# Skewed SBUF placement of the matmul operands (u_hi, w_hi/w_lo, forms, xs) and 64-byte alignment of the overlaid regions

A Trainium2 kernel in raw Bass, reviewed for correctness before it was run.

## The reference

~~~python
import jax, jax.numpy as jnp
from jax import lax
import numpy as np
D_MODEL = 2048
BATCH = 1
SEQ = 512
DEPTH = 1
PLE_DIM = 256
D_FF = 4 * D_MODEL
MIX_WIDTH = D_MODEL
HG_WIDTH = MIX_WIDTH // 2
HG_HEAD_DIM = 128
HG_HEADS = HG_WIDTH // HG_HEAD_DIM
GLA_WIDTH = MIX_WIDTH - HG_WIDTH
GLA_HEADS = 4
GLA_DV = GLA_WIDTH // GLA_HEADS
GLA_DK = GLA_DV // 2
GLA_KEY_WIDTH = GLA_HEADS * GLA_DK
GLA_GATE_RANK = 16
GLA_GATE_NORM = 16.0
CONV_WIDTH = 4
CHUNK = 64
EPS = 1e-6
SPLIT_POINTS = (
    HG_WIDTH,
    2 * HG_WIDTH,
    3 * HG_WIDTH,
    4 * HG_WIDTH,
    4 * HG_WIDTH + GLA_KEY_WIDTH,
    4 * HG_WIDTH + 2 * GLA_KEY_WIDTH,
    4 * HG_WIDTH + 2 * GLA_KEY_WIDTH + GLA_WIDTH,
    4 * HG_WIDTH + 2 * GLA_KEY_WIDTH + 2 * GLA_WIDTH,
)
IN_WIDTH = 4 * HG_WIDTH + 2 * GLA_KEY_WIDTH + 2 * GLA_WIDTH + GLA_GATE_RANK
CONV_CH = 2 * GLA_KEY_WIDTH + GLA_WIDTH
kernel_name = "hgrn2_gla_parallel_hybrid"
def rmsnorm(x, g):
    xf = x.astype(jnp.float32)
    y = xf * lax.rsqrt(jnp.mean(xf * xf, axis=-1, keepdims=True) + EPS)
    return (y * g.astype(jnp.float32)).astype(x.dtype)
def head_rmsnorm(o, g):
    B, S, H, dv = o.shape
    y = o * lax.rsqrt(jnp.mean(o * o, axis=-1, keepdims=True) + EPS)
    return (y * g.astype(jnp.float32).reshape(H, dv)).reshape(B, S, H * dv)
def causal_short_conv(x, w):
    S = x.shape[1]
    xp = jnp.pad(x, ((0, 0), (CONV_WIDTH - 1, 0), (0, 0)))
    return sum(xp[:, j:j + S] * w[j] for j in range(CONV_WIDTH))
def chunked_gated_recurrence(q, k, v, log_a):
    B, S, H, dk = q.shape
    dv = v.shape[-1]
    n = S // CHUNK
    def to_chunks(t):
        return t.astype(jnp.float32).reshape(B, n, CHUNK, H, t.shape[-1]).transpose(1, 0, 3, 2, 4)
    qc, kc, vc, ac = to_chunks(q), to_chunks(k), to_chunks(v), to_chunks(log_a)
    causal = jnp.tril(jnp.ones((CHUNK, CHUNK), dtype=bool))[:, :, None]
    def step(state, inp):
        qi, ki, vi, ai = inp
        b = jnp.cumsum(ai, axis=2)
        diff = b[:, :, :, None, :] - b[:, :, None, :, :]
        decay = jnp.exp(jnp.where(causal, diff, -jnp.inf))
        scores = jnp.einsum('bhtc,bhsc,bhtsc->bhts', qi, ki, decay)
        o_intra = jnp.einsum('bhts,bhsv->bhtv', scores, vi)
        o_inter = jnp.einsum('bhtc,bhcv->bhtv', qi * jnp.exp(b), state)
        b_last = b[:, :, -1:, :]
        k_dec = ki * jnp.exp(b_last - b)
        new_state = jnp.exp(b_last[:, :, 0, :])[..., None] * state + jnp.einsum('bhsc,bhsv->bhcv', k_dec, vi)
        return new_state, o_intra + o_inter
    state0 = jnp.zeros((B, H, dk, dv), jnp.float32)
    _, o = lax.scan(step, state0, (qc, kc, vc, ac))
    return o.transpose(1, 0, 3, 2, 4).reshape(B, S, H, dv)
def setup_inputs(seed: int = 0) -> dict:
    key = jax.random.key(seed)
    ks = jax.random.split(key, 24)
    f32 = jnp.float32
    def nrm(k, shape, scale):
        return jax.random.normal(k, shape, f32) * scale
    def gain(k, shape):
        return 1.0 + 0.02 * jax.random.normal(k, shape, f32)
    return {
        "x": nrm(ks[0], (BATCH, SEQ, D_MODEL), 1.0),
        "p": nrm(ks[1], (DEPTH, BATCH, SEQ, PLE_DIM), 1.0),
        "g_mix": gain(ks[2], (DEPTH, D_MODEL)),
        "w_in": nrm(ks[3], (DEPTH, D_MODEL, IN_WIDTH), D_MODEL ** -0.5),
        "lb_logits": nrm(ks[4], (DEPTH, HG_WIDTH), 1.0),
        "g_hg_norm": gain(ks[5], (DEPTH, HG_WIDTH)),
        "conv_w": nrm(ks[6], (DEPTH, CONV_WIDTH, CONV_CH), CONV_WIDTH ** -0.5),
        "w_gla_gate": nrm(ks[7], (DEPTH, GLA_GATE_RANK, GLA_KEY_WIDTH), GLA_GATE_RANK ** -0.5),
        "b_gla_gate": nrm(ks[8], (DEPTH, GLA_KEY_WIDTH), 0.1),
        "g_gla_norm": gain(ks[9], (DEPTH, GLA_WIDTH)),
        "w_out": nrm(ks[10], (DEPTH, MIX_WIDTH, D_MODEL), MIX_WIDTH ** -0.5),
        "g_mlp": gain(ks[11], (DEPTH, D_MODEL)),
        "w_up": nrm(ks[12], (DEPTH, D_MODEL, D_FF), D_MODEL ** -0.5),
        "w_down": nrm(ks[13], (DEPTH, D_FF, D_MODEL), D_FF ** -0.5),
        "g_ple": gain(ks[14], (DEPTH, D_MODEL)),
        "w_pg": nrm(ks[15], (DEPTH, D_MODEL, D_MODEL), D_MODEL ** -0.5),
        "w_pp": nrm(ks[16], (DEPTH, PLE_DIM, D_MODEL), PLE_DIM ** -0.5),
        "g_final": gain(ks[17], (D_MODEL,)),
    }
def reference(x, p, g_mix, w_in, lb_logits, g_hg_norm, conv_w, w_gla_gate, b_gla_gate,
              g_gla_norm, w_out, g_mlp, w_up, w_down, g_ple, w_pg, w_pp, g_final):
    f32 = jnp.float32
    B, S, _ = x.shape
    lb_cum = jnp.cumsum(jax.nn.softmax(lb_logits.astype(f32), axis=0), axis=0)
    h = x
    for l in range(DEPTH):
        u = rmsnorm(h, g_mix[l])
        z = u @ w_in[l]
        hq, hf, hi, hg, gq, gk, gv, gr, ga = jnp.split(z, SPLIT_POINTS, axis=-1)
        lb = lb_cum[l] - lb_cum[0]
        log_f = jnp.logaddexp(jnp.log(lb), jnp.log1p(-lb) + jax.nn.log_sigmoid(hf.astype(f32)))
        k_h = -jnp.expm1(log_f)
        hs = (B, S, HG_HEADS, HG_HEAD_DIM)
        o_h = chunked_gated_recurrence(hq.reshape(hs), k_h.reshape(hs), hi.reshape(hs), log_f.reshape(hs))
        y_h = head_rmsnorm(o_h, g_hg_norm[l]) * jax.nn.silu(hg.astype(f32))
        qkv = jax.nn.silu(causal_short_conv(jnp.concatenate([gq, gk, gv], axis=-1), conv_w[l]))
        cq, ck, cv = jnp.split(qkv, (GLA_KEY_WIDTH, 2 * GLA_KEY_WIDTH), axis=-1)
        log_alpha = jax.nn.log_sigmoid((ga @ w_gla_gate[l] + b_gla_gate[l]).astype(f32)) / GLA_GATE_NORM
        ks_ = (B, S, GLA_HEADS, GLA_DK)
        o_g = chunked_gated_recurrence((cq * GLA_DK ** -0.5).reshape(ks_), ck.reshape(ks_),
                                       cv.reshape(B, S, GLA_HEADS, GLA_DV), log_alpha.reshape(ks_))
        y_g = head_rmsnorm(o_g, g_gla_norm[l]) * jax.nn.silu(gr.astype(f32))
        y = jnp.concatenate([y_h, y_g], axis=-1).astype(h.dtype)
        h = h + y @ w_out[l]
        m = rmsnorm(h, g_mlp[l]) @ w_up[l]
        h = h + jnp.square(jax.nn.relu(m)) @ w_down[l]
        gate = jax.nn.sigmoid(rmsnorm(h, g_ple[l]) @ w_pg[l])
        h = h + gate * (p[l] @ w_pp[l])
    return rmsnorm(h, g_final)
_drawn_inputs = setup_inputs
def setup_inputs(seed=0):
    import zlib
    import numpy as np
    out = dict(_drawn_inputs(seed))
    spreads = {}
    factors = {'g_mix': 2.698,
     'g_hg_norm': 88.39,
     'w_gla_gate': 4.88,
     'b_gla_gate': 41.476,
     'g_gla_norm': 93.001,
     'g_mlp': 11.916,
     'g_ple': 200.0,
     'g_final': 22.337,
     'p': 8.0,
     'w_pg': 8.0,
     'w_pp': 8.0}
    for name, (base, spread) in spreads.items():
        noise = np.random.default_rng([zlib.crc32(name.encode()), seed]).standard_normal(out[name].shape)
        drawn = base * np.exp(spread * noise) if base else spread * noise
        out[name] = __import__('jax').numpy.asarray(drawn.astype(out[name].dtype))
    for name, factor in factors.items():
        out[name] = (out[name] * factor).astype(out[name].dtype)
    return out
~~~

## The kernel before

This version passed the check below.

Parts that the change does not touch are left out, as marked.

~~~python
import math
from contextlib import ExitStack
import concourse.bass as bass
from concourse import mybir
F32 = mybir.dt.float32
F32R = mybir.dt.float32r
BF16 = mybir.dt.bfloat16
U8 = mybir.dt.uint8
ALU = mybir.AluOpType
ACT = mybir.ActivationFunctionType
ds = bass.ds
P = 128
S = 512
NT = S // P
D = 2048
KT = D // P
HG_HEADS, GLA_HEADS = 8, 4
HEADS = HG_HEADS + GLA_HEADS
HG_W = HG_HEADS * P
GLA_KW = GLA_HEADS * P
GLA_W = GLA_HEADS * 2 * P
RANK = 16
IN_W = 4 * HG_W + 2 * GLA_KW + 2 * GLA_W + RANK
FF = 4 * D
PLE = 256
EPS = 1e-6
GATE_NORM = 16.0
CONV = 4
LEVELS = 7
EXP_MAX = 85.0
LN_SHIFT = 62
LN_MAX = 41.0
EARLY = 3
LAG = 8
SPLIT = 8
PARTS = 4
PART_AT = {1: (0, 0), 4: (0, 1), 6: (0, 2), 8: (1, 0), 9: (0, 3), 10: (1, 1), 12: (1, 2), 14: (1, 3)}
BEHIND = 6
FIRST_BANK = 6
AFTER = 3
ALPHA_AT = 10
COL_Q, COL_F, COL_I, COL_G = 0, HG_W, 2 * HG_W, 3 * HG_W
COL_GQ = 4 * HG_W
COL_GK = COL_GQ + GLA_KW
COL_GV = COL_GK + GLA_KW
COL_GR = COL_GV + GLA_W
COL_CODE = IN_W - P
HG_UNITS, GLA_UNITS = 4, 6
U_HG = 0
U_CODE = U_HG + HG_UNITS * HG_HEADS
U_GLA = U_CODE + 1
U_OUT = U_GLA + GLA_UNITS * GLA_HEADS
U_MLP = U_OUT + KT
CH = 8
PAIRS = CH // 2
CHUNKS = FF // P // CH
UPS = CHUNKS * CH
U_DOWN = U_MLP + UPS
OUT_BANKS = ((1, 0, 6, 7), (2, 3, 4, 5))
OUT_QUADS = KT // 4
HALF = S // 2
GROUPS = 2 * CHUNKS
PRODUCTS = 7
HUS = 2 * PRODUCTS
GATES = GROUPS * HUS
GATE_HUS = 9
ROUNDS = ((0, (0, 1, 2, 3)), (1, (0, 1, 2, 3)), (2, (0, 1, 2, 3)), (3, (0, 1)), (3, (2, 3)))
LAST = len(ROUNDS) - 1
QUADS = (0, 8, 4, 12)
FORM_AT = (0, 1, 3, 4, 5, 2, 6)
FORM_A11, FORM_A12, FORM_SUMS = 0, 1, 3
UP_PAIRS = UPS // 2
UP_SLOTS = PRODUCTS * UP_PAIRS
TSUM_AT = (0, 1, 2, 3, 0, 1, 2, 0)
V_CONV, V_MIX, V_MLP, V_PLE, V_FINAL = 0, 64, 80, 96, 112
W_HG, W_GLA, W_LB, W_BG = 0, 8, 16, 24
N_VEC2 = 28
Y_EARLY = 2
SIG_V, SIG_A = 4, 3
POOL_STEPS = 9 + 6 * LEVELS + 4 + 1
LEVEL_AT = [(3, 0), (3, 256), (4, 0), (4, 256), (5, 0), (5, 256), (6, 0)]
# ... lines 82 to 84 left out
        self.h = h
        self.H = HG_HEADS + h if self.gla else h
        self.vt = 2 if self.gla else 1
        self.units = GLA_UNITS if self.gla else HG_UNITS
        self.late = 5 if self.gla else 4
    def before(self, per_hg, per_gla):
        return per_hg * HG_HEADS + per_gla * self.h if self.gla else per_hg * self.h
    def sigmoid(self, what, j=0):
        if self.gla:
            return 2 * HG_HEADS + GLA_UNITS * self.h + (4 if what == "gate" else 0) + j
        return 2 * self.h + (1 if what == "gate" else 0)
    def operands(self):
        return self.sigmoid("conv", 1) if self.gla else self.sigmoid("key")
    def unit(self, j):
        return Unit(U_GLA + j, GLA_UNITS, self.h) if self.gla else Unit(U_HG + j, HG_UNITS, self.h)
class Unit:
    def __init__(self, first, per=0, i=0):
        self.first, self.per, self.i = first, per, i
        self.u = first + per * i
        self.slot = first % 2
        self.turn = first // 2 + per // 2 * i
    def next(self):
        return Unit(self.first + 1, self.per, self.i)
def build(nc, x, p, g_mix, w_in, lb_logits, g_hg_norm, conv_w, w_gla_gate, b_gla_gate, g_gla_norm,
          w_out, g_mlp, w_up, w_down, g_ple, w_pg, w_pp, g_final, out):
    x_tok = x[0].rearrange("(t q) d -> q t d", q=P)
    p_tok = p[0, 0].rearrange("(t q) d -> q t d", q=P)
    out_tok = out[0].rearrange("(t q) d -> q t d", q=P)
    w_in_k = w_in[0].rearrange("(k q) n -> q k n", q=P)
    w_out_k = w_out[0].rearrange("(k q) n -> q k n", q=P)
    w_up_k = w_up[0].rearrange("(k q) n -> q k n", q=P)
    w_down_k = w_down[0].rearrange("(k q) n -> q k n", q=P)
    w_pg_k = w_pg[0].rearrange("(k q) n -> q k n", q=P)
    w_pp_k = w_pp[0].rearrange("(k q) n -> q k n", q=P)
    h_dram = nc.dram_tensor("h_scratch", (4, P, 4, S), F32, kind="Internal").ap()
    forms_dram = nc.dram_tensor("forms_scratch", (CHUNKS, 2 * PRODUCTS, P, PAIRS, HALF), F32, kind="Internal").ap()
    ctx = ExitStack()
    with ctx:
        def sb(name, shape, dt=F32, stack=None):
            return (stack or ctx).enter_context(nc.sbuf_tensor(name, shape, dt))
        def sem(name):
            return ctx.enter_context(nc.semaphore(name))
        def tile(t, i):
            return t[:, ds(i, 1), :].rearrange("q o s -> q (o s)")
        region0 = -(-nc.sbuf_base // 64) * 64
        u_hi = sb("u_hi", [P, KT, S], F32R)
        u_lo = sb("u_lo", [P, KT, S], F32R)
        w_raw = sb("w_raw", [P, 2, D])
        w_hi = sb("w_hi", [P, 2, D], F32R)
        w_lo = sb("w_lo", [P, 2, D], F32R)
        ident = sb("ident", [P, P])
        ones = sb("ones", [P, P])
        vec1 = sb("vec1", [P, P])
        vec2 = sb("vec2", [P, N_VEC2])
        lb_e = sb("lb_e", [P, HG_HEADS])
        lb_r = sb("lb_r", [P, HG_HEADS])
        lb = sb("lb", [P, HG_HEADS])
        minus_one_plus_lb = sb("minus_one_plus_lb", [P, HG_HEADS])
        one_col = sb("one_col", [P, 1])
        ln_scale_col = sb("ln_scale_col", [P, 1])
        ln_shift_col = sb("ln_shift_col", [P, 1])
        x_sum = sb("x_sum", [P, NT * NT])
        x_rs = sb("x_rs", [P, 3, NT])
        rs_u = sb("rs_u", [P, S])
        reg1, reg2 = ExitStack(), ExitStack()
        region1 = nc.sbuf_base
        y = sb("y", [P, KT, S], stack=reg1)
        inverse = y[:, KT - 2, :]
        code = y[:, KT - 1, :]
        w_gate = y[:, KT - 3, :]
        x_in = y[:, :, :].rearrange("q (t c) s -> q t (c s)", t=NT)
        def mx(name, shape, dt=F32):
            return sb(name, shape, dt, reg2)
        zf = mx("zf", [P, S])
        zq = mx("zq", [P, S])
        zv = mx("zv", [P, 2, S])
        kk = mx("kk", [P, S])
        b = mx("b", [P, S])
        tmp = mx("tmp", [P, 3, S])
        kl = mx("kl", [P, 4, 256])
        kk_back = mx("kk_back", [P, NT // 2, P])
        kd_back = mx("kd_back", [P, P])
        zv_back = mx("zv_back", [P, 2, NT // 2, P])
        ql = mx("ql", [P, 4, 256])
        conv_in = mx("conv_in", [P, CONV - 1 + S])
        masks = mx("masks", [P, LEVELS, 256], U8)
        mask_diag = mx("mask_diag", [P, S], U8)
        scan_mask = mx("scan_mask", [P, S], BF16)
        zg = mx("zg", [P, 2, S])
        ez = mx("ez", [P, S])
        norm = mx("norm", [P, 3, S])
        A = mx("A", [P, NT * S])
        V = mx("V", [P, NT, 2 * P])
        decay01 = mx("decay01", [P, 1])
        w_gate_h = mx("w_gate_h", [P, P])
        x_square = zg[:, 0, :]
        x_rs_diag = norm[:, 2, :]
        rows1 = norm[:, 0, 0:P]
        rows2 = norm[:, 1, 0:P]
        mask_f = V[:, 0:2, :].rearrange("q a c -> q (a c)")
        reg2.close()
        reg1.close()
        def at(name, offset, shape, dt=F32):
            return nc.alloc_sbuf_tensor_at(name, shape, dt, offset=offset)
        h = at("h", region1 + KT * D, [P, KT, S])
        region2 = region1 + 2 * KT * D
        araw = at("araw", region2, [P, 4, S])
        ring = at("ring", region1 + 4 * D, [P, 3, D])
        sums = at("sums", region2 + 11 * D, [P, 4, HALF])
        stage = at("stage", region2 + 4 * D, [P, PRODUCTS, 2, HALF], F32R)
        tok = at("tok", region2 + 13 * D, [P, 3, NT])
        rs_neg = at("rs_neg", region2 + 13 * D + 64, [P, NT])
        rs_mlp = at("rs_mlp", region2 + 13 * D + 128, [P, 2, NT])
        forms = at("forms", region0, [P, PRODUCTS, 2, 4 * HALF], F32R)
        xs = at("xs", region0, [P, 2, 4, 2, 2, 2, HALF], F32R)
        xd = at("xd", region1, [P, 2, KT // 2, 2, HALF], F32R)
        x11 = at("x11", region1 + KT * D, [P, KT // 2, 2, HALF], F32R)
        raw2 = at("raw2", region1 + KT * D + 8 * D, [P, 2, D])
        tsum = at("tsum", region2 + 4 * D, [P, 4, 4, HALF])
        up_s3 = at("up_s3", region2 + 11 * D, [P, KT // 2, P])
        minus_a = rs_u[:, 0:HALF]
        x1 = at("x1", region1, [P, 4, S], F32R)
        x2 = at("x2", region2, [P, 12, S], F32R)
        x3 = at("x3", region0, [P, 16, S], F32R)
        out_row0 = at("out_row0", region1, [P, D])
        out_rows = at("out_rows", region2, [P, 3, D])
        gate_e = at("gate_e", region0 + 16 * D, [P, NT, S])
        gate_inv = at("gate_inv", region0 + 20 * D, [P, 2, S])
        pp = at("pp", region0 + 22 * D, [P, NT, S])
        g_out = at("g_out", region0 + 26 * D, [P, D])
        squares = at("squares", region0 + 30 * D, [P, S])
        p_in = at("p_in", region0 + 32 * D, [P, NT, PLE])
        pp_raw = at("pp_raw", region0 + 34 * D, [P, 2, S])
        p_hi = at("p_hi", region0 + 36 * D, [P, 2, S], F32R)
        p_lo = at("p_lo", region0 + 38 * D, [P, 2, S], F32R)
        bank = [ctx.enter_context(nc.psum_tensor(f"bank{i}", [P, S], F32)) for i in range(8)]
        rows_landed, gate_landed, p_landed = sem("rows_landed"), sem("gate_landed"), sem("p_landed")
        w11_landed, w12_landed, w21_landed, w22_landed = (
            sem("w11_landed"), sem("w12_landed"), sem("w21_landed"), sem("w22_landed"))
        form_landed = [sem(f"form_landed{j}") for j in range(PRODUCTS)]
        pg_landed = [sem(f"pg_landed{i}") for i in range(3)]
        pp_landed, g_landed, form_stored = sem("pp_landed"), sem("g_landed"), sem("form_stored")
        x_landed = [sem(f"x_landed{c}") for c in range(NT)]
        h_landed = sem("h_landed")
        out_stored = sem("out_stored")
        raw_landed = [sem("raw_landed0"), sem("raw_landed1")]
        mix_landed = sem("mix_landed")
        first_landed = [sem(f"first_landed{j}") for j in range(PARTS - 1)]
        first_hi, first_lo = sem("first_hi"), sem("first_lo")
        pool_step, vec_ps, vec_ready, lb_step, lb_exp = (
            sem("pool_step"), sem("vec_ps"), sem("vec_ready"), sem("lb_step"), sem("lb_exp"))
        w_hi_ready, w_lo_ready = sem("w_hi_ready"), sem("w_lo_ready")
        z_done, z_evac = sem("z_done"), sem("z_evac")
        u_hi_ready, u_lo_ready = sem("u_hi_ready"), sem("u_lo_ready")
        y_lo_ready = sem("y_lo_ready")
        u_read = sem("u_read")
        xT_ps = sem("xT_ps")
        x_squared, x_stat_step, x_stat_act = sem("x_squared"), sem("x_stat_step"), sem("x_stat_act")
        diag_ready, last_squared = sem("diag_ready"), sem("last_squared")
        stat_ps = sem("stat_ps")
# ... lines 245 to 307 left out
            engine.dma_start(rows1[V_MIX:V_MIX + KT, :], g_mix[0].rearrange("(c q) -> c q", q=P)).then_inc(mix_landed, 16)
        def load_rows(engine):
            groups = [(rows2, at, n, g.rearrange("(c q) -> c q", q=P))
                      for at, n, g in ((W_LB, 8, lb_logits[0]), (W_HG, 8, g_hg_norm[0]), (W_GLA, 8, g_gla_norm[0]),
                                       (W_BG, 4, b_gla_gate[0]))]
            groups += [(rows1, V_CONV, 64, conv_w[0].rearrange("j (c q) -> (j c) q", q=P))]
            groups += [(rows1, at, KT, g.rearrange("(c q) -> c q", q=P))
                       for at, g in ((V_MLP, g_mlp[0]), (V_PLE, g_ple[0]), (V_FINAL, g_final))]
            for rows, at, n, src in groups:
                engine.dma_start(rows[at:at + n, :], src).then_inc(rows_landed, 16)
        def part_cols(j):
            return slice(j * D // PARTS, (j + 1) * D // PARTS)
        def group(G):
            return G // 2, G % 2
        def w_half(s):
            at = (s + 2) % 4
            return slice(at % 2 * 4 * HALF, (at % 2 + 1) * 4 * HALF), at // 2
        def hi_half(s):
            cols, at = w_half(s)
            return w_hi[:, at, cols]
        def lo_half(s):
            cols, at = w_half(s)
            return w_lo[:, at, cols]
        def r11(G):
            return ring[:, 0, :] if G else w_raw[:, 0, :]
        def r12(G):
            return ring[:, 1, :]
        def r21(G):
            return w_raw[:, 1, :]
        def r22(G):
            return w_raw[:, 0, :] if G % 2 else ring[:, 2, :]
        def r5(G):
            return ring[:, 2, :] if G % 2 else w_raw[:, 0, :] if G else raw2[:, 1, :]
        def raw_up(p, u):
            return raw2[:, u, :] if p % 2 else w_raw[:, 1 - u, :]
        def block_up(p, f, k):
            return raw_up(p, f).rearrange("q (i b m) -> q i b m", b=2, m=P)[:, :, k, :]
        def source_up(p, j):
            return (block_up(p, 0, 0), block_up(p, 0, 1), block_up(p, 0, 0), up_s3[:, :, :], block_up(p, 1, 0),
                    block_up(p, 1, 1), block_up(p, 0, 1))[j]
        def form_up(j, i, lo):
            if j == 0:
                return x11[:, i, lo, :]
            if j in (1, 6):
                return xd[:, 1 if j == 1 else 0, i, lo, :]
            return xs[:, (j - 2) // 2, i // 2, j % 2, i % 2, lo, :]
        def x_sum_form(i, lo):
            return xs[:, :, i // 2, :, i % 2, lo, :]
        def x_sum_of(i):
            return tsum[:, TSUM_AT[i], :, :].rearrange("q (a b) s -> q a b s", a=2)
        def blocks_of_x(i):
            first, second = araw[:, 2 * (i % 2), :], araw[:, 2 * (i % 2) + 1, :]
            return first[:, 0:HALF], first[:, HALF:S], second[:, 0:HALF], second[:, HALF:S]
        def blocks_of_a(p):
            return araw[:, 2 * p % 4, :], araw[:, (2 * p + 1) % 4, :]
        def part(t, i):
            return t[:, i * 4 * HALF:(i + 1) * 4 * HALF]
        def block_of_h(b, t):
            return h[:, 4 * b:4 * b + 4, t * P:(t + 1) * P]
        def by_tile(ps):
            return ps.rearrange("q (k c) -> q k c", c=P)
        def turn_tile(n):
            return QUADS[n // 4] + n % 4
        def xg(n, lo):
            if n < 2:
                return x1[:, 2 * n + lo, :]
            if n < 8:
                return x2[:, 2 * n + lo - 4, :]
            return x3[:, 2 * (n - 8) + lo, :]
        def quad(q, i):
            return w_pg_k[:, QUADS[i]:QUADS[i] + 4, q * S:(q + 1) * S]
        def round_of(q, t):
            return q + (q == NT - 1 and t >= 2)
        def gate_clamped(q, t):
            return 5 * NT * q + ((1, 2, 7, 12) if q < NT - 1 else (1, 2, 11, 16))[t]
        def gate_added(q, t):
            return 5 * NT * q + ((6, 11, 16, 20) if q < NT - 1 else (6, 10, 15, 20))[t]
        def out_row(t):
            return out_rows[:, t - 1, :] if t else out_row0[:, :]
        def round_done(q, t):
            return sum(len(tiles) - 1 for _, tiles in ROUNDS[:round_of(q, t)]) + ROUNDS[round_of(q, t)][1].index(t) + 1
        def h_tile(k, t):
            return h[:, k, t * P:(t + 1) * P]
        def turn_bank(n):
            return bank[2 + n % 4 if n < 8 else (1, 0, 6, 7, 6, 7, 1, 3)[n - 8]]
        def place_in(r, pos):
            return pos if pos < 4 else pos - 1
        def half_unit_of(r, pos):
            z = place_in(r, pos)
            return (z + 4) % 8 if r == LAST - 1 else z
        def quad_of(r, pos):
            return NT * r + (place_in(r, pos) // 2 if r < LAST else place_in(r, pos) // 2 - 2)
        def split_of(r, pos):
# ... lines 401 to 405 left out
        def _(sp):
# ... lines 407 to 418 left out
            def load_out(n):
                q, i = n // OUT_QUADS, n % OUT_QUADS
                load(Unit(U_OUT + n), w_out_k[:, 4 * i:4 * i + 4, q * S:(q + 1) * S], 4)
            first = Head("hg", 0)
            def load_part(j):
                k, n = j * KT // PARTS, KT // PARTS
# ... lines 425 to 433 left out
            load_x(2)
            load_hg(first, 1)
            load_x(3)
            load_hg(first, 2)
            load_hg(first, 3)
            sp.wait_ge(gate_zeroed, 1)
            for rows in (P - RANK, P - 2 * RANK):
# ... lines 441 to 471 left out
            def load_form(c, j):
                f = FORM_AT[j]
                sp.wait_ge(form_stored, 16 * PAIRS * (c + 1))
                sp.dma_start(forms[:, f, :, :].rearrange("q l (k s) -> q l k s", k=PAIRS).bitcast(F32),
                             forms_dram[c, 2 * f:2 * f + 2].rearrange("l q k s -> q l k s")).then_inc(form_landed[j], 16)
            def load_down(dst, G, row, col, landed):
# ... lines 478 to 498 left out
            for p in range(2, UP_PAIRS):
                sp.wait_ge(up_lo_ready, PRODUCTS * (p - 2) + 6)
                load_up(p, 1)
                sp.wait_ge(up_lo_ready, PRODUCTS * (p - 2) + 7)
                load_up(p, 0)
                if p >= 3:
                    store_forms(p - 3)
            last_pair = PRODUCTS * (UP_PAIRS - 1)
            sp.wait_ge(up_lo_ready, last_pair - 1)
            load_down(r11(0), 0, 0, 0, w11_landed)
# ... lines 509 to 538 left out
            for G in range(GROUPS):
# ... lines 540 to 567 left out
                if G == 0:
                    load_h(3)
                for j in range(4, PRODUCTS):
                    next_form(j)
            sp.wait_ge(half_lo, GATES)
# ... lines 573 to 668 left out
        def _(act):
            load_mix(act)
            act.preload_act_table_set("natural_log_exp_and_others")
            def split_hi(unit, done):
                if not isinstance(done, int) or done > 0:
                    act.wait_ge(z_done, done)
                act.wait_ge(raw_landed[unit.slot], 16 * unit.turn + 16)
                act.activation(w_hi[:, unit.slot, :], w_raw[:, unit.slot, :], ACT.Copy).then_inc(w_hi_ready, 1)
            def rms_ln_exp(buf, step, count, done, n):
                act.wait_ge(step, count)
# ... lines 679 to 790 left out
            def part_hi(u, j):
                if u == 0 and j < PARTS - 1:
                    act.wait_ge(first_landed[j], 16)
                else:
                    act.wait_ge(raw_landed[u], 16)
                act.activation(w_hi[:, u, part_cols(j)], w_raw[:, u, part_cols(j)], ACT.Copy)\
                    .then_inc(first_hi if j < PARTS - 1 else w_hi_ready, 1)
            def square_x(n):
# ... lines 799 to 805 left out
            for k in range(KT):
                if k in PART_AT:
                    part_hi(*PART_AT[k])
                act.wait_ge(xT_ps, k + 1)
                act.activation(u_hi[:, k, :], bank[2 + k % 6][:, :], ACT.Identity,
                               scale=vec1[:, V_MIX + k:V_MIX + k + 1]).then_inc(u_hi_ready, 1)
                if k == 9:
# ... lines 813 to 829 left out
            def split_y(tiles):
                for k in tiles:
                    act.activation(u_hi[:, k, :], y[:, k, :], ACT.Copy).then_inc(u_hi_ready, 1)
            def split_y_read(tiles):
                for k in tiles:
# ... lines 835 to 884 left out
            def up_hi(s):
                p, j = s // PRODUCTS, s % PRODUCTS
                if s < 4:
                    act.wait_ge(z_done, U_OUT + KT - 1 + s // 2)
# ... lines 889 to 939 left out
            def forms_hi(p, sums_too=True):
                a = araw[:, 2 * p % 4, :], araw[:, (2 * p + 1) % 4, :]
                act.wait_ge(a_ready, 2 * p + 2)
                if p:
                    act.wait_ge(form_stored, 16 * p)
                act.activation(stage[:, FORM_A11, 0, :], a[0][:, 0:HALF], ACT.Copy).then_inc(form_hi, 1)
                act.activation(stage[:, FORM_A12:FORM_A12 + 2, 0, :], a[1].rearrange("q (r s) -> q r s", r=2), ACT.Copy)\
                    .then_inc(form_hi, 1)
                act.wait_ge(sum_step, 3 * p + 3)
                act.activation(stage[:, FORM_SUMS:, 0, :], sums[:, :, :], ACT.Copy).then_inc(form_hi, 1)
            def copy_up(p, dst, bk, sign, kind=ACT.Copy):
                act.activation(dst, bank[bk + p % 2][:, 0:HALF], kind, scale=sign).then_inc(up_copied, 1)
            def last_copy(p):
                act.wait_ge(up_done, PRODUCTS * p + 7)
                copy_up(p, blocks_of_a(p)[0][:, HALF:S], 0, -1.0, ACT.Relu)
            def square_up(p):
                a1, a2 = blocks_of_a(p)
                act.wait_ge(up_added, 3 * p + 1)
                act.activation(a1[:, 0:HALF], a1[:, 0:HALF], ACT.Relu).then_inc(up_relu, 1)
                act.wait_ge(up_copied, 5 * p + 5)
                act.wait_ge(up_relu, 2 * p + 1)
# ... lines 961 to 965 left out
            def copies(p, j):
                a1, a2 = blocks_of_a(p)
                if j in (1, 3, 4, 5):
                    act.wait_ge(up_done, PRODUCTS * p + j)
                if j == 1:
                    if p >= 2:
                        act.wait_ge(form_lo, p - 1)
                    else:
                        act.wait_ge(xs_sum, KT // 2 - 1 + p)
                        act.wait_ge(xd_ready, KT // 2 - 1 + p)
                        act.wait_ge(x22_ready, KT // 2 - 1 + p)
                    copy_up(p, a1[:, 0:HALF], 0, 1.0)
                    if p == 0:
                        x_sums_hi(7)
                if j == 3:
                    copy_up(p, a2[:, 0:HALF], 0, 1.0)
                if j == 4:
                    copy_up(p, a2[:, HALF:S], 4, -1.0)
                if j == 5:
                    if p:
# ... lines 986 to 1013 left out
            for s in range(UP_SLOTS):
                p, j = s // PRODUCTS, s % PRODUCTS
                if j == 0 and p:
                    last_copy(p - 1)
# ... lines 1018 to 1180 left out
        def _(v):
            def split_lo(unit):
                v.wait_ge(w_hi_ready, unit.u + 1)
                if isinstance(unit.u, int) and unit.u == U_CODE:
                    hi = w_hi[:, unit.slot, :].rearrange("q (k c) -> q k c", c=P)
                    raw = w_raw[:, unit.slot, :].rearrange("q (k c) -> q k c", c=P)
                    v.tensor_tensor(hi[:, :, P - 2 * RANK:P - RANK], raw[:, :, P - RANK:P],
                                    hi[:, :, P - RANK:P].bitcast(F32), ALU.subtract).then_inc(w_lo_ready, 1)
                    return
                v.tensor_tensor(w_lo[:, unit.slot, :], w_raw[:, unit.slot, :],
                                w_hi[:, unit.slot, :].bitcast(F32), ALU.subtract).then_inc(w_lo_ready, 1)
            def evacuate(unit, dst, bk=None):
                v.wait_ge(z_done, unit.u + 1)
# ... lines 1194 to 1284 left out
            def difference(hd, lv):
                L = LEVELS * hd.H
# ... lines 1287 to 1299 left out
            def level_products(hd, levels):
                for lv in levels:
                    L = LEVELS * hd.H + lv
# ... lines 1303 to 1471 left out
            def part_lo(u, j):
# ... lines 1473 to 1475 left out
                else:
                    v.wait_ge(w_hi_ready, u + 1)
                v.tensor_tensor(w_lo[:, u, part_cols(j)], w_raw[:, u, part_cols(j)],
                                w_hi[:, u, part_cols(j)].bitcast(F32), ALU.subtract)\
                    .then_inc(first_lo if j < PARTS - 1 else w_lo_ready, 1)
            v.wait_ge(vec_ps, 1)
            v.tensor_copy(vec1[:, V_MIX:V_MIX + KT], bank[1][:, S - KT:S]).then_inc(vec_ready, 1)
            logit = vec2[:, W_LB:W_LB + HG_HEADS]
            for k in range(KT):
# ... lines 1485 to 1487 left out
                v.scalar_tensor_tensor(out=u_lo[:, k, :], in0=bank[2 + k % 6][:, :],
                                       scalar=vec1[:, V_MIX + k:V_MIX + k + 1],
                                       in1=u_hi[:, k, :].bitcast(F32), op0=ALU.mult,
                                       op1=ALU.subtract).then_inc(u_lo_ready, 1)
                if k == 6:
# ... lines 1493 to 1531 left out
            def split_y(tiles):
                for k in tiles:
                    v.wait_ge(u_hi_ready, KT + k + 1)
                    v.tensor_tensor(u_lo[:, k, :], y[:, k, :], u_hi[:, k, :].bitcast(F32), ALU.subtract)\
                        .then_inc(y_lo_ready, 1)
            iteration(last, Head("gla", GLA_HEADS - 2), lambda: split_y(range(Y_EARLY)),
# ... lines 1538 to 1582 left out
            def up_lo(s):
                p, j = s // PRODUCTS, s % PRODUCTS
                v.wait_ge(up_hi_ready, s + 1)
                v.tensor_tensor(by_tile(lo_half(s)), source_up(p, j), by_tile(hi_half(s).bitcast(F32)), ALU.subtract)                    .then_inc(up_lo_ready, 1)
            def up_sum_3(p):
# ... lines 1588 to 1593 left out
                if p:
                    v.wait_ge(up_lo_ready, PRODUCTS * (p - 1) + 4)
                v.tensor_tensor(up_s3[:, :, :], block_up(p, 0, 0), block_up(p, 1, 0), ALU.subtract).then_inc(up_sum, 1)
            def up_sum_1(p):
                v.wait_ge(up_sum, 4 * p + 1)
                v.tensor_tensor(block_up(p, 1, 0), block_up(p, 1, 1), block_up(p, 1, 0), ALU.subtract).then_inc(up_sum, 1)
            def up_sum_2(p):
                v.wait_ge(up_sum, 4 * p + 2)
                v.wait_ge(up_lo_ready, PRODUCTS * p + 1)
                v.scalar_tensor_tensor(out=block_up(p, 0, 0), in0=block_up(p, 1, 0), scalar=-1.0, in1=block_up(p, 0, 0),
                                       op0=ALU.mult, op1=ALU.subtract).then_inc(up_sum, 1)
            def up_sum_4(p):
                v.wait_ge(up_sum, 4 * p + 3)
                v.wait_ge(up_lo_ready, PRODUCTS * p + 2)
                v.scalar_tensor_tensor(out=block_up(p, 0, 1), in0=block_up(p, 0, 0), scalar=-1.0, in1=block_up(p, 0, 1),
                                       op0=ALU.mult, op1=ALU.subtract).then_inc(up_sum, 1)
# ... lines 1610 to 1650 left out
            up_sum_4(0)
            def row_sum(first, n, step, at):
                sums_of = x_sum[:, :].rearrange("q (a t) -> q a t", t=NT)[:, :, first:first + n]
                for i, width in enumerate((2, 1)):
                    if i:
# ... lines 1656 to 1658 left out
                v.wait_ge(step, at + 2)
            def row_mean(buf, first, n, step, at):
                row_sum(first, n, step, at)
                mean_square(buf, x_sum[:, first:first + n], D, step)
            def mlp_mean():
                v.wait_ge(mix_squared, NT * NT)
# ... lines 1665 to 1671 left out
            def forms_sum(p):
                a1, a2 = araw[:, 2 * p % 4, :], araw[:, (2 * p + 1) % 4, :]
                a11, a21, a12, a22 = a1[:, 0:HALF], a1[:, HALF:S], a2[:, 0:HALF], a2[:, HALF:S]
                ns2, s3, s1, s4 = (sums[:, i, :] for i in range(4))
                v.wait_ge(a_ready, 2 * p + 2)
                if p:
                    v.wait_ge(form_lo, p)
                if p < UP_PAIRS - 1:
                    v.wait_ge(up_lo_ready, PRODUCTS * (p + 1) + 4)
                v.tensor_tensor(s1, a22, a21, ALU.subtract).then_inc(sum_step, 1)
                v.tensor_tensor(s3, a11, a21, ALU.subtract)
# ... lines 1683 to 1688 left out
            def forms_lo(p):
                a1, a2 = araw[:, 2 * p % 4, :], araw[:, (2 * p + 1) % 4, :]
                v.wait_ge(form_hi, 3 * p + 1)
                v.tensor_tensor(stage[:, FORM_A11, 1, :], a1[:, 0:HALF], stage[:, FORM_A11, 0, :].bitcast(F32), ALU.subtract)
                v.wait_ge(form_hi, 3 * p + 2)
                v.tensor_tensor(stage[:, FORM_A12:FORM_A12 + 2, 1, :], a2.rearrange("q (r s) -> q r s", r=2),
# ... lines 1695 to 1725 left out
            def add_products(u):
                j = u % PRODUCTS
                A = 2 if u // PRODUCTS % 2 == 0 else 0
                bk = (A, 4, A, 6, A, 6, A)[j]
                sign = (0, 0, 0, 1, 1, 0, 1)[j]
                rows, cols = ((0, 0), (0, 0), (1, 0), (1, 1), (1, 1), (1, 0), (0, 1))[j]
                b = 2 * cols + u // PRODUCTS % 2
                for t in range(2):
                    if t:
# ... lines 1735 to 1737 left out
                    if u:
                        v.wait_ge(added, 2 * u + t - 1)
                    if u < 2 * PRODUCTS and t == 0:
                        v.wait_ge(h_back[b], 16)
                    dst = block_of_h(b, 2 * rows + t)
# ... lines 1743 to 1745 left out
            def add_up(p, which):
                a1, a2 = blocks_of_a(p)
                if which == 1:
                    v.wait_ge(up_copied, 5 * p + 1)
                    v.wait_ge(up_done, PRODUCTS * p + 2)
                    dst, src = a1[:, 0:HALF], bank[2 + p % 2][:, 0:HALF]
                elif which == 2:
                    v.wait_ge(up_copied, 5 * p + 4)
                    dst, src = a2[:, HALF:S], minus_a
                else:
                    v.wait_ge(up_copied, 5 * p + 2)
                    v.wait_ge(up_done, PRODUCTS * p + 6)
                    dst, src = a2[:, 0:HALF], bank[4 + p % 2][:, 0:HALF]
                v.tensor_tensor(dst, dst, src, ALU.add).then_inc(up_added, 1)
            for s in range(UP_SLOTS):
                p, j = s // PRODUCTS, s % PRODUCTS
                more = p + 1 < UP_PAIRS
                if j == 4 and more:
# ... lines 1764 to 1938 left out
        def _(pe):
# ... lines 1940 to 1943 left out
            def wtiles(unit, k, m=0, cols=P):
                at = k * cols + m * P
                return w_hi[:, unit.slot, at:at + P], w_lo[:, unit.slot, at:at + P]
            def product(unit, r, bk, between=(), rows=range(KT), read=None):
                pe.wait_ge(w_lo_ready, unit.u + 1)
                if not isinstance(r, int) or r >= 2:
                    pe.wait_ge(z_evac, r - 1)
                for k in rows:
                    if k in between:
                        between[k]()
                    last = tri(bank[bk][:, :], *wtiles(unit, k), u_hi[:, k, :], u_lo[:, k, :], k == 0, k == KT - 1)
                    if read is not None and k < KT - 1:
                        last.then_inc(read, 1)
# ... lines 1957 to 2023 left out
            def first_iteration(hd):
                def step(j, k):
                    last = tri(bank[j][:, :], *wtiles(hd.unit(j), k), u_hi[:, k, :], u_lo[:, k, :], k == 0, k == KT - 1)
                    if k == KT - 1:
                        last.then_inc(z_done, 1)
# ... lines 2029 to 2102 left out
            for k in range(KT):
                both = wtiles(Unit(U_CODE), k)[0]
                pe.matmul(bank[U_CODE % 2][:, :], both, u_hi[:, k, :], start=k == 0, stop=False)
                last_t = pe.matmul(bank[U_CODE % 2][:, :], both, u_lo[:, k, :], start=False, stop=k == KT - 1)
            last_t.then_inc(z_done, 1)
# ... lines 2108 to 2113 left out
            def out_step(q, i, t, k):
                at = k * S
                slot = Unit(U_OUT + OUT_QUADS * q + i).slot
                rows, y_at = slice(t * P, (t + 1) * P), 4 * i + k
                return tri(bank[OUT_BANKS[q % 2][t]][:, :], u_hi[:, y_at, rows], u_lo[:, y_at, rows],
                           w_hi[:, slot, at:at + S], w_lo[:, slot, at:at + S], y_at == 0, y_at == KT - 1)
            def first_quad():
                pe.wait_ge(w_lo_ready, U_OUT + 1)
# ... lines 2122 to 2194 left out
            def turns_of(q, i):
                if q == 3 and i == 3:
                    return {2: lambda: (turn_last(0), turn_last(1)), 3: lambda: turn_last(2)}
                first = {(2, 1): 0, (2, 2): 4, (3, 1): 8}[q, i] if (q, i) in ((2, 1), (2, 2), (3, 1)) else None
                return () if first is None else {t: (lambda n=first + t: turn_out(n)) for t in range(NT)}
            first_quad()
            for q in range(NT):
# ... lines 2202 to 2204 left out
            def up_product(p, j, rows=range(KT // 2)):
                s = PRODUCTS * p + j
                whi, wlo = hi_half(s), lo_half(s)
                bk = (0, 2, 0, 4, 0, 4, 0)[j] + p % 2
# ... lines 2209 to 2224 left out
                for i in rows:
                    if p == 0:
                        pe.wait_ge(x22_ready if j == 6 else xd_ready if j < 2 else xs_ready, i + 1)
                    cols = slice(i * P, (i + 1) * P)
                    last_mm = tri(bank[bk][:, 0:HALF], whi[:, cols], wlo[:, cols], form_up(j, i, 0), form_up(j, i, 1),
                                  j in (0, 1, 3) and i == 0, i == KT // 2 - 1, shared=j != 1)
                if KT // 2 - 1 in rows:
# ... lines 2232 to 2242 left out
            for s in range(4, UP_SLOTS):
                up_product(s // PRODUCTS, s % PRODUCTS)
            def down_half(G, l):
                s, j, i = HUS * G + l, l // 2, l % 2
                f = FORM_AT[j]
                A = 2 if G % 2 == 0 else 0
# ... lines 2249 to 2251 left out
                if i == 0:
# ... lines 2253 to 2258 left out
                    if G == 1 and j == 0:
                        pe.wait_ge(up_copied, 5 * UP_PAIRS)
                    free = 2 * PRODUCTS * G + (-14, -10, 2, -2, 6, 8, 10)[j]
                    if free > 0:
                        pe.wait_ge(added, free)
                for t in range(2):
                    for k in range(2):
                        at = (2 * i + k) * HALF + t * P
                        cols = slice(k * S, (k + 1) * S)
                        last = tri(bank[bk + t][:, :], forms[:, f, 0, at:at + P], forms[:, f, 1, at:at + P],
# ... lines 2269 to 2292 left out
            def gate_half(r, pos, between=(), tokens=None):
# ... lines 2294 to 2309 left out
                for t in tiles if tokens is None else tokens:
# ... lines 2311 to 2322 left out
                    if t in between:
                        between[t]()
            def turns(first):
                return {t: (lambda n=first + t: turn(n)) for t in range(NT)}
            for r in range(LAST + 1):
# ... lines 2328 to 2343 left out
_INS = ["x", "p", "g_mix", "w_in", "lb_logits", "g_hg_norm", "conv_w", "w_gla_gate", "b_gla_gate", "g_gla_norm",
        "w_out", "g_mlp", "w_up", "w_down", "g_ple", "w_pg", "w_pp", "g_final"]
def kernel(**inputs):
# ... lines 2347 to 2351 left out
    for name in _INS:
        a = np.ascontiguousarray(inputs[name])
        arrays[f"in_{name}"] = a
        args.append(nc.dram_tensor(f"in_{name}", a.shape, mybir.dt.from_np(a.dtype), kind="ExternalInput").ap())
    args.append(nc.dram_tensor("out_0", (1, S, D), F32, kind="ExternalOutput").ap())
# ... lines 2357 to 2360 left out
~~~

## The change

The change staggers the matmul operands in SBUF so that neighbouring tiles and slots start at different 16-byte offsets within a 64-byte line. `SKEW = 4` floats are added to each `u_hi` tile, to each of the seven `forms`, and to each block of `xs`, and `2 * SKEW` between the two slots of `w_hi` and between those of `w_lo` (now two views of one tensor, `w_parts`). `region1` is rounded up to 64 bytes, as `region0` already was. The arithmetic and the semaphores stay as they are; only addresses move.

~~~diff
--- before.py
+++ after.py
@@ -28,8 +28,9 @@
 CONV = 4
 LEVELS = 7
 EXP_MAX = 85.0
 LN_SHIFT = 62
+SKEW = 4
 LN_MAX = 41.0
 EARLY = 3
 LAG = 8
 SPLIT = 8
@@ -126,13 +127,14 @@
             return ctx.enter_context(nc.semaphore(name))
         def tile(t, i):
             return t[:, ds(i, 1), :].rearrange("q o s -> q (o s)")
         region0 = -(-nc.sbuf_base // 64) * 64
-        u_hi = sb("u_hi", [P, KT, S], F32R)
+        u_hi = sb("u_hi", [P, KT, S + SKEW], F32R)[:, :, 0:S]
         u_lo = sb("u_lo", [P, KT, S], F32R)
         w_raw = sb("w_raw", [P, 2, D])
-        w_hi = sb("w_hi", [P, 2, D], F32R)
-        w_lo = sb("w_lo", [P, 2, D], F32R)
+        w_parts = sb("w_parts", [P, 2 * 2 * (D + 2 * SKEW) + 4 * SKEW], F32R)
+        w_hi = w_parts[:, 0:2 * (D + 2 * SKEW)].rearrange("q (s c) -> q s c", s=2)[:, :, 0:D]
+        w_lo = w_parts[:, 2 * (D + 2 * SKEW) + SKEW:4 * (D + 2 * SKEW) + SKEW].rearrange("q (s c) -> q s c", s=2)[:, :, 0:D]
         ident = sb("ident", [P, P])
         ones = sb("ones", [P, P])
         vec1 = sb("vec1", [P, P])
         vec2 = sb("vec2", [P, N_VEC2])
@@ -146,9 +148,9 @@
         x_sum = sb("x_sum", [P, NT * NT])
         x_rs = sb("x_rs", [P, 3, NT])
         rs_u = sb("rs_u", [P, S])
         reg1, reg2 = ExitStack(), ExitStack()
-        region1 = nc.sbuf_base
+        region1 = -(-nc.sbuf_base // 64) * 64
         y = sb("y", [P, KT, S], stack=reg1)
         inverse = y[:, KT - 2, :]
         code = y[:, KT - 1, :]
         w_gate = y[:, KT - 3, :]
@@ -194,10 +196,11 @@
         stage = at("stage", region2 + 4 * D, [P, PRODUCTS, 2, HALF], F32R)
         tok = at("tok", region2 + 13 * D, [P, 3, NT])
         rs_neg = at("rs_neg", region2 + 13 * D + 64, [P, NT])
         rs_mlp = at("rs_mlp", region2 + 13 * D + 128, [P, 2, NT])
-        forms = at("forms", region0, [P, PRODUCTS, 2, 4 * HALF], F32R)
-        xs = at("xs", region0, [P, 2, 4, 2, 2, 2, HALF], F32R)
+        forms = at("forms", region0, [P, PRODUCTS, 8 * HALF + SKEW], F32R)[:, :, 0:8 * HALF]\
+            .rearrange("q f (l s) -> q f l s", l=2)
+        xs = at("xs", region0, [P, 2, 4, 8 * HALF + SKEW], F32R)
         xd = at("xd", region1, [P, 2, KT // 2, 2, HALF], F32R)
         x11 = at("x11", region1 + KT * D, [P, KT // 2, 2, HALF], F32R)
         raw2 = at("raw2", region1 + KT * D + 8 * D, [P, 2, D])
         tsum = at("tsum", region2 + 4 * D, [P, 4, 4, HALF])
@@ -349,11 +352,12 @@
             if j == 0:
                 return x11[:, i, lo, :]
             if j in (1, 6):
                 return xd[:, 1 if j == 1 else 0, i, lo, :]
-            return xs[:, (j - 2) // 2, i // 2, j % 2, i % 2, lo, :]
+            first = ((j % 2 * 2 + i % 2) * 2 + lo) * HALF
+            return xs[:, (j - 2) // 2, i // 2, first:first + HALF]
         def x_sum_form(i, lo):
-            return xs[:, :, i // 2, :, i % 2, lo, :]
+            return xs[:, :, i // 2, 0:8 * HALF].rearrange("q a (b c l s) -> q a b c l s", b=2, c=2, l=2)[:, :, :, i % 2, lo, :]
         def x_sum_of(i):
             return tsum[:, TSUM_AT[i], :, :].rearrange("q (a b) s -> q a b s", a=2)
         def blocks_of_x(i):
             first, second = araw[:, 2 * (i % 2), :], araw[:, 2 * (i % 2) + 1, :]
~~~

## The check

The check is the build for the chip, then a run in the instruction-level simulator with its race detector on. The run must end, and the outputs must be finite and agree with the reference within bounds. The ways it can end:

A. it passes
B. a data race: two accesses to the same memory (SBUF, PSUM or DRAM) that nothing orders, a PSUM bank conflict among them
C. a semaphore race: a wait that different increments can meet, or an increment or clear that is not ordered with a wait and can change what the wait sees
D. deadlock or hang: instructions wait on each other for ever, whether the build finds the cycle, the simulator stops, or the run times out
E. NaN or inf turns up in an output or on the way
F. wrong values: finite, but they differ from the reference by more than the check allows
G. a read of memory that was never written or still holds another tile's data, or an access out of bounds
H. the build refuses the kernel: no space, an operand or instruction that the hardware rules do not allow, or a check of the builder such as low-precision accumulation
I. the chip stops the program with an error

## The review, before the run

No semaphore or loop count changes, so C and D are unlikely. The risk is in hand-made overlays, whose hidden waits were tuned to the old byte boundaries.

**Shapes and views.** The `w_lo` slice ends at 4·2056+4 = 8228 of 8240 floats. The four slots start at 0, 2056, 4116 and 6172 floats and do not overlap. `x_sum_form` still gives (q, 2, 2, HALF), matching `x_sum_of`. `form_up`'s `first` reproduces the old (j%2, i%2, lo) order. The padding is never read. These are safe.

**Space.** `u_hi` grows by 256 bytes and the weight parts by 192, so 448 in all. With 64-byte allocation the sequence from `u_hi` to `w_gate_h` ends 212992 bytes above `u_hi`. That is about the 208 KiB the Trainium skill's SBUF page gives as usable. With 32-byte allocation it ends 288 bytes lower, and about 130 bytes remain. It is tight, and a nonzero starting base could make the build refuse it.

**region1.** If the allocator pads to 64, the rounding does nothing. If it pads to 32, `region1` is `y` + 32. Overlays based on `region1` keep their mutual distances; only their edges against the mixing buffers move. Small risk.

**forms against xs.** Both use a stride of 8208 bytes, so form f lies exactly on xs block f. Loads of the forms over `xs` keep their old block mapping.

**forms against the gate buffers.**
- Form 2 now reaches 32 bytes into row 12 of `x3`, form 3 reaches 48 bytes into `gate_e`, and form 4 reaches 64 bytes into `gate_inv`.
- Turns 12 to 15 need h quad 12, whose last product is j=6, so all form reads are over by then.
- Turns 8 to 11 need j=5 and touch only forms 0 and 1.
- The gate evacuations need every turn. These are safe.

**p buffers.** `w_raw` now starts at region0 + 32D + 256. `p_in` starts in the dead tail of `u_lo`. `p_hi` straddles the two raw slots, but it is derived from `p_in`, which already needs slot 0 free. Likely safe.

**xs against u_hi/u_lo.** This place deserves the least trust.
- Previously block (a, ii) of `xs`, 8192 bytes, lay exactly on tiles 4·ii to 4·ii+3 of `u_hi` (a=0) or `u_lo` (a=1).
- The odd order, with `i // 2` outside `j % 2`, has no other evident use than reuse quad by quad. `out_step` reads `y_at = 4 * i + k`, so quad 0 is free after step (3,0), while quad 3 is still to be read.
- Turns 8 to 11 run at (3,1). The sums for i=0..3 can therefore be split into `xs` during (3,1) and (3,2).

New addresses:
- `u_hi` tile k starts at 2064k, so tile 15 holds 30960..33008. `u_lo` starts at 33024.
- xs (0, ii) starts at 8208·ii, below quad ii at 8256·ii. It spills only into earlier quads, which have already been read.
- xs (1, ii) for ii ≥ 1 also spills only backwards.
- xs (1, 0) starts at 4·8208 = 32832. It covers the last 176 bytes of `u_hi[:, 15, :]`, columns 468 to 511.

Those bytes are the hi half of form j=4 for i=0, written by the ScalarE split. `u_hi[:, 15, 384:512]` is the stationary operand of the last out step (q=3, i=3, t=3, k=3). If the i=0 split waits only for quad 0, that step reads MLP sums in place of y. The error lands in tokens 468 to 511 and output columns 1536 to 2047, far beyond rounding.

**Race or wrong value.** `turn_last(0)` and `turn_last(1)` come at t=2 of (3,3) and need the q=3 additions into h. If VectorE splits the i=0 sums before those additions, the natural time order, the chain ScalarE write → VectorE → PE turn → t=3 read orders the overwrite before the read. The detector then stays silent and the result is wrong. If the lo split comes after the additions, this chain does not order the overwrite before the read, and unless another does it is a data race. If the hidden wait covers the whole out phase, the kernel passes.

A 26%, B 26%, C 1%, D 1%, E 1%, F 35%, G 2%, H 8%, I 0%.

Forecast: F

## The result

The version read memory that it had not written, or went out of bounds.

~~~text
RuntimeError: Attempt to read data for sbuf tensor u_hi (id: 6) accessed memory that's potentially conflicting with
  - xs_58 (line 190, 
~~~

## The repair

A later version passed the same check. Against the failing version:

~~~diff
--- before.py
+++ after.py
@@ -193,19 +193,19 @@
         araw = at("araw", region2, [P, 4, S])
         ring = at("ring", region1 + 4 * D, [P, 3, D])
         sums = at("sums", region2 + 11 * D, [P, 4, HALF])
         stage = at("stage", region2 + 4 * D, [P, PRODUCTS, 2, HALF], F32R)
         tok = at("tok", region2 + 13 * D, [P, 3, NT])
         rs_neg = at("rs_neg", region2 + 13 * D + 64, [P, NT])
         rs_mlp = at("rs_mlp", region2 + 13 * D + 128, [P, 2, NT])
         forms = at("forms", region0, [P, PRODUCTS, 8 * HALF + SKEW], F32R)[:, :, 0:8 * HALF]\
             .rearrange("q f (l s) -> q f l s", l=2)
-        xs = at("xs", region0, [P, 2, 4, 8 * HALF + SKEW], F32R)
+        xs = at("xs", region0, [P, 2 * KT * (S + SKEW) + 8 * D], F32R)
         xd = at("xd", region1, [P, 2, KT // 2, 2, HALF], F32R)
         x11 = at("x11", region1 + KT * D, [P, KT // 2, 2, HALF], F32R)
         raw2 = at("raw2", region1 + KT * D + 8 * D, [P, 2, D])
         tsum = at("tsum", region2 + 4 * D, [P, 4, 4, HALF])
         up_s3 = at("up_s3", region2 + 11 * D, [P, KT // 2, P])
         minus_a = rs_u[:, 0:HALF]
         x1 = at("x1", region1, [P, 4, S], F32R)
         x2 = at("x2", region2, [P, 12, S], F32R)
         x3 = at("x3", region0, [P, 16, S], F32R)
@@ -342,27 +342,30 @@
         def r5(G):
             return ring[:, 2, :] if G % 2 else w_raw[:, 0, :] if G else raw2[:, 1, :]
         def raw_up(p, u):
             return raw2[:, u, :] if p % 2 else w_raw[:, 1 - u, :]
         def block_up(p, f, k):
             return raw_up(p, f).rearrange("q (i b m) -> q i b m", b=2, m=P)[:, :, k, :]
         def source_up(p, j):
             return (block_up(p, 0, 0), block_up(p, 0, 1), block_up(p, 0, 0), up_s3[:, :, :], block_up(p, 1, 0),
                     block_up(p, 1, 1), block_up(p, 0, 1))[j]
+        def xs_pair(n):
+            first, step = n * (D + SKEW), KT * (S + SKEW) - n * SKEW
+            return xs[:, first:first + 2 * step].rearrange("q (a c) -> q a c", a=2)[:, :, 0:8 * HALF]
         def form_up(j, i, lo):
             if j == 0:
                 return x11[:, i, lo, :]
             if j in (1, 6):
                 return xd[:, 1 if j == 1 else 0, i, lo, :]
             first = ((j % 2 * 2 + i % 2) * 2 + lo) * HALF
-            return xs[:, (j - 2) // 2, i // 2, first:first + HALF]
+            return xs_pair(i // 2)[:, (j - 2) // 2, first:first + HALF]
         def x_sum_form(i, lo):
-            return xs[:, :, i // 2, 0:8 * HALF].rearrange("q a (b c l s) -> q a b c l s", b=2, c=2, l=2)[:, :, :, i % 2, lo, :]
+            return xs_pair(i // 2).rearrange("q a (b c l s) -> q a b c l s", b=2, c=2, l=2)[:, :, :, i % 2, lo, :]
         def x_sum_of(i):
             return tsum[:, TSUM_AT[i], :, :].rearrange("q (a b) s -> q a b s", a=2)
         def blocks_of_x(i):
             first, second = araw[:, 2 * (i % 2), :], araw[:, 2 * (i % 2) + 1, :]
             return first[:, 0:HALF], first[:, HALF:S], second[:, 0:HALF], second[:, HALF:S]
         def blocks_of_a(p):
             return araw[:, 2 * p % 4, :], araw[:, (2 * p + 1) % 4, :]
         def part(t, i):
             return t[:, i * 4 * HALF:(i + 1) * 4 * HALF]
~~~

## Which parts matter

Each of these was run through the same check:

- only the part of the repair at lines 202 to 202 (from `xs = at("xs", region0, [P, 2, 4, 8 * HALF + SKEW], F32R)`) of the failing version: was refused by the build ("IndexError: too many indices for AP: access pattern is 2-dimensional, but 4 were indexed /   line 672, in build: @block.scalar /   line 920, in _: x_sums_hi(0)")
- only the part of the repair at lines 351 to 351 (from `def form_up(j, i, lo):`) of the failing version: read memory that it had not written, or went out of bounds, as before
- the repair without its part at lines 202 to 202 (from `xs = at("xs", region0, [P, 2, 4, 8 * HALF + SKEW], F32R)`) of the failing version: was refused by the build ("IndexError: slice (Some(0), Some(16512), None) for dimension 1 is out of range [0, 2] for [128, 2, 4, 2052] /   line 923, in _: x_sums_hi(0) /   line 891, in x_sums_hi: act.activation(x_sum_form(i, 0), x_sum_of(i), ACT.Copy).then_inc(xs_hi, 1)")
- the repair without its part at lines 357 to 359 (from `return xs[:, (j - 2) // 2, i // 2, first:first + HALF]`) of the failing version: was refused by the build ("IndexError: too many indices for AP: access pattern is 2-dimensional, but 4 were indexed /   line 675, in build: @block.scalar /   line 923, in _: x_sums_hi(0)")

## Why

**The fault.** The change pads `u_hi` and `xs` at different places, and `xs` lies over `u_hi` and `u_lo`.

`u_hi = sb("u_hi", [P, KT, S + SKEW], F32R)[:, :, 0:S]` gives every tile 516 floats, so 16 tiles take 8256. With `u_lo` placed directly after it, `u_lo` starts at float 8256.

`xs = at("xs", region0, [P, 2, 4, 8 * HALF + SKEW], F32R)` pads once per block of four tiles. Each block takes 2052 floats, so block (1, 0) starts at 4·2052 = 8208. That is 48 floats before `u_lo`.

Tile 15 of `u_hi` holds floats 7740 to 8252. Block (1, 0) therefore covers its last 44 floats, columns 468 to 511. Before the change block (1, 0) began at 8·4·2·256/2 = 8192, exactly where `u_lo` began.

**The events.** The ScalarE program calls `x_sums_hi(0)`, whose instruction is `act.activation(x_sum_form(i, 0), x_sum_of(i), ACT.Copy).then_inc(xs_hi, 1)`. For i = 0 and a = 1 it writes floats 8208 to 8463 and 9232 to 9487, so it takes in those 44 floats.

A later read of `u_hi` meets them. The tool reports that the read "accessed memory that's potentially conflicting with" `xs_58`. Its line 190 is the `return nc.alloc_sbuf_tensor_at` inside `at`, three lines above `araw` at 193. It names the allocation and not the write.

The likely reader is `out_step`, which reads `u_hi[:, y_at, rows]`. With i = 3, k = 3 and t = 3 it reads columns 384 to 511 of tile 15.

**Why only this block.** Blocks (0, 1) to (0, 3) start at 2052, 4104 and 6156. They reach back 8, 20 and 32 data floats into the quad of `u_hi` before their own. The repair leaves these overlaps in place and passes, so they are not what failed the check. Blocks (1, 1) to (1, 3) lie wholly inside `u_lo`. They reach back 44, 40 and 36 floats into the quad of `u_lo` before their own. The repair removes these overlaps too, so the runs do not test them, but the message names a read of `u_hi`.

**The repair.** `xs_pair(n)` takes `first = n * (D + SKEW)` and `step = KT * (S + SKEW) - n * SKEW`. Block (0, n) stays at 2052n. Block (1, n) moves to 2052n + 8256 − 4n = 8256 + 2048n, which is exactly quad n of the unpadded `u_lo`.

Nothing of `xs` then touches tile 15 beyond float 8204, where block (0, 3) ends, as it already did. This is a cure and not a silenced check, because the stray write no longer lands in `u_hi[:, 15, :]`. The second-half blocks lose the skew between one another.

**The runs of parts.** They do not isolate the `step` line.
- Line 202 alone, the repair without line 202, and the repair without lines 357 to 359 were each refused with an IndexError. The flat shape, the helper and its two users must agree.
- The helper alone is called by nobody and left the failure as it was.

The flat length in line 202 only has to hold the slices. The largest ends at 6156 + 2·8244 = 22644 floats, against 32896 allocated.

**Not involved.** The repair leaves `w_parts`, `forms` and `region1` alone and passes. It also keeps the padding of `u_hi`, which is one side of the mismatch.

**Not settled.** The message is cut off, and the failing read and the waits in `x_sums_hi` are not printed. Whether the write and the read were also unordered is open. The adjacency of `u_hi` and `u_lo` is inferred; the repair's `step` relies on it.

## On a chip

Very likely, though the waits are not printed: by the layout the overwritten bytes are y data for tokens 468 to 511, so a matmul that reads them after the write multiplies finite but wrong numbers, and no error need arise. The Trainium skill's page on SBUF describes an access that runs past its tensor simply touching whatever is allocated next, so tensor names give no protection there. No run on a chip is shown.

## The review in hindsight

The review found the cause and chose another letter. It had the two tensors, the 176 bytes, columns 468 to 511, the ScalarE split as writer and the out step on tile 15 as reader.

The step that went wrong is "The detector then stays silent and the result is wrong." It assumed that only the race detector and the final comparison stand between the overwrite and the outcome. The check's list already names, under G, a read of memory that "still holds another tile's data". Bytes written through `xs` and then read through `u_hi`, two tensors on one address, are that case.

On the review's own ordered story, write first and read afterwards, the refusal comes at the read. No output exists to compare at that point. G received 2% where the review's own finding pointed at it.

The remaining 26% for passing rested on waits that are left out above, which was a fair doubt. The space and `region1` worries did not come true.

## What to carry to other kernels

When padding is added to a buffer under a hand-placed overlay, recompute the start of every overlay block against every tile beneath it, in elements. One pad per tile and one pad per block of four drift apart; here the gap was largest, 48 floats, where one underlying tensor ends and the next begins. A backward spill into a tile that is still to be read destroys its data, so check which instruction reads that tile last and what orders that read before the write. If a write through one SBUF tensor lands on bytes that a matmul (not a transpose) later reads through another, expect this simulator to refuse the read before a wrong number can reach the output.
